# A change to a kernel

A Trainium2 kernel in raw Bass. Each change is traced through the code before it is run; then its result is given, and at the end why.

## The inputs

From the reference program:

~~~python
D_MODEL = 1024
BATCH = 1
SEQ = 1024
DEPTH = 1
DEC_BATCH = 8
DEC_SEQ = 1
PAST_LEN = 2048
PAGE_SIZE = 128
H_A = 8
HD_A = 64
D_A = H_A * HD_A
D_LORA_W = 64
D_LORA_A = 64
D_LORA_G = 128
GN_EPS = 64e-5
H_Q = 8
H_KV = 2
G_Q = H_Q // H_KV
HD_B = 64
D_B = H_Q * HD_B
WINDOW = 128
ATTN_BLOCK = 128
N_KEYS = 128
N_EXPERTS = N_KEYS * N_KEYS
PEER_HEADS = 8
PEER_DKEY = 256
PEER_HALF = PEER_DKEY // 2
PEER_TOPK = 16
PEER_BLOCK = 128
OFF_R = 0
OFF_K = OFF_R + D_A
OFF_V = OFF_K + D_A
OFF_WD = OFF_V + D_A
OFF_AD = OFF_WD + D_LORA_W
OFF_GD = OFF_AD + D_LORA_A
SHIFT_W = OFF_GD + D_LORA_G
OFF_Q = SHIFT_W
OFF_KB = OFF_Q + D_B
OFF_VB = OFF_KB + H_KV * HD_B
OFF_GA = OFF_VB + H_KV * HD_B
OFF_GB = OFF_GA + D_MODEL
D_IN = OFF_GB + D_MODEL
N_MOD = 6
LN_EPS = 1e-5
DEEPNORM_ALPHA = (2.0 * DEPTH) ** 0.25
DEEPNORM_BETA = (8.0 * DEPTH) ** -0.25
NEG_INF = -1e30
kernel_name = 'rwkv7_swa_sink_peer_deepnorm_step'
~~~

The reference program's inputs, by name, type and shape:

~~~text
x_prompt: float32 [1, 1024, 1024]
x_sample: float32 [8, 1, 1024]
state_wkv: float32 [1, 8, 8, 64, 64]
state_shift: float32 [1, 8, 1792]
cache_k_win: float32 [1, 8, 128, 2, 64]
cache_v_win: float32 [1, 8, 128, 2, 64]
c_prompt: float32 [1, 1024]
c_sample: float32 [8, 1024]
ln_in_g: float32 [1024]
ln_in_b: float32 [1024]
w_ada: float32 [1, 1024, 6144]
b_ada: float32 [1, 6144]
w_in: float32 [1, 1024, 4608]
mu_shift: float32 [1, 1792]
rwkv_w0: float32 [1, 512]
rwkv_w2: float32 [1, 64, 512]
rwkv_a0: float32 [1, 512]
rwkv_a2: float32 [1, 64, 512]
rwkv_g2: float32 [1, 128, 512]
rwkv_k_k: float32 [1, 512]
rwkv_k_a: float32 [1, 512]
rwkv_r_k: float32 [1, 8, 64]
rwkv_gn_g: float32 [1, 512]
rwkv_gn_b: float32 [1, 512]
attn_sinks: float32 [1, 8]
w_pa: float32 [1, 512, 1024]
w_pb: float32 [1, 512, 1024]
w_o: float32 [1, 1024, 1024]
ln1_g: float32 [1, 1024]
ln1_b: float32 [1, 1024]
peer_wq: float32 [1, 1024, 2048]
peer_sub_keys: float32 [1, 2, 128, 128]
peer_u: float32 [1, 16384, 1024]
peer_v: float32 [1, 16384, 1024]
ln2_g: float32 [1, 1024]
ln2_b: float32 [1, 1024]
~~~

## The kernel

This version passes the check below. Parts that the changes do not touch are left out, as marked.

~~~python
from contextlib import ExitStack
import concourse.bass as bass
from concourse import mybir
F32 = mybir.dt.float32
F32R = mybir.dt.float32r
BF16 = mybir.dt.bfloat16
U32 = mybir.dt.uint32
ALU = mybir.AluOpType
ACT = mybir.ActivationFunctionType
AX_X = mybir.AxisListType.X
P = 128
D = 1024
KD = D // P
# ... lines 14 to 32 left out
NKEY = 128
# ... lines 34 to 37 left out
    at = 0
# ... lines 39 to 43 left out
NCONST = _layout(CONST, [("ident", 128), ("mean", 128), ("iota", 128), ("iota16", 16), ("fold", 1 + NS), ("ones", 1),
# ... lines 45 to 68 left out
        self.tag, self.at, self.ns, self.before = tag, at, ns, before
# ... lines 70 to 79 left out
def kernel_program(nc, io):
    with ExitStack() as top:
# ... lines 82 to 99 left out
        consts = sb(top, "consts", [P, NCONST])
# ... lines 101 to 110 left out
        for s, n in enumerate(("dh", "dl")):
# ... lines 112 to 186 left out
def col(consts, name):
    at, n = CONST[name]
    return consts[:, at:at + n]
def vec(vecs, name, k=None):
    at, n = VEC[name]
# ... lines 192 to 195 left out
class Ada:
    def __init__(self, nc, sb, pb, sems, ph, consts, vecs, mod, c, slabs, first, count, tag):
        self.nc, self.consts, self.vecs, self.mod, self.c = nc, consts, vecs, mod, c
# ... lines 199 to 225 left out
    def turn(self, pe, n):
        pe.wait_ge(self.row_ready, n + 1)
        for j in range(2):
            mm = self.nc.tensor.matmul(self.turned_ps[:, n, j], self.row[:, n % 2, j * P:(j + 1) * P],
                                       col(self.consts, "fold"), start=True, stop=True)
# ... lines 231 to 238 left out
        at, size = 2 * self.first, 2 * self.count
# ... lines 240 to 333 left out
class Norm:
    def __init__(self, nc, sb, pb, sm, ph, consts, vecs, x, name):
        self.nc, self.consts, self.vecs, self.x, self.name = nc, consts, vecs, x, name
        self.mean = sb(ph, f"mean_{name}", [P, NT, TN])
# ... lines 338 to 347 left out
    def sums(self, out, src):
        for k in range(KD):
            mm = self.nc.tensor.matmul(out[:, 0:TN], col(self.consts, "mean"), src[:, k], start=k == 0, stop=k == KD - 1)
# ... lines 351 to 360 left out
    def copy(self, act, t):
        act.wait_ge(self.mean_summed, t + 2)
        self.nc.scalar.activation(self.mean[:, t], self.mean_ps[t % 2][:, 0:TN], ACT.Copy).then_inc(self.mean_ready, 1)
# ... lines 364 to 366 left out
    def root(self, act, t):
        act.wait_ge(self.var_summed, t + 2)
        self.nc.scalar.activation(self.rstd[:, t], self.var_ps[t % 2][:, 0:TN], ACT.Sqrt,
                                  bias=col(self.consts, "ln_eps")).then_inc(self.std_ready, 1)
    def centre(self, dve):
        for t in range(NT):
            dve.wait_ge(self.mean_ready, t + 2)
            self.nc.vector.tensor_tensor(self.tile(t), self.tile(t), self.mean[:, t].unsqueeze(1).to_broadcast([P, KD, TN]),
# ... lines 375 to 397 left out
        at = slice(TP // 2, TP // 2 + NS)
# ... lines 399 to 402 left out
def rwkv_inputs(nc, io, sb, pb, sems, consts, vecs, part, h, ya, ob, kt, kh, bh, vt, sgd, pc, w, w_loaded, x_stored, last, edge, beside,
# ... lines 404 to 410 left out
    for p in range(NP):
        uses += [("decay", p), ("rate", p)]
        for q, name in enumerate(("square", "bonus", None)):
            if p + 1 < NP:
                uses.append(("in", FIRST + 3 * (p + 1) + q))
            else:
                uses.append(("side", q))
            if name:
                uses.append((name, p))
    uses += [("side", q) for q in range(3, sides)]
    place = {u: i for i, u in enumerate(uses)}
# ... lines 422 to 428 left out
    with ExitStack() as ph:
        tag = part.tag
        w_small = sb(ph, f"w_small_{tag}", [P, NP, P])
        before = sb(ph, "before", [P, 14, NS]) if part.ns else None
# ... lines 433 to 451 left out
        with nc.Block(no_gpsimd_drain=True) as block:
# ... lines 453 to 494 left out
            def _(pe):
                def across(use, lhsT, src):
                    for t, tok in enumerate(tiles_of):
# ... lines 498 to 502 left out
                for use in uses:
# ... lines 504 to 511 left out
                    if what in ("in", "side"):
# ... lines 513 to 515 left out
                        for t, tok in enumerate(tiles_of):
# ... lines 517 to 528 left out
                    elif what == "square":
                        pe.wait_ge(sq_ready, n + 1)
                        across(use, col(consts, "headsum"), tmp)
                    else:
                        pe.wait_ge(rk_ready, n + 1)
                        across(use, col(consts, "headsum"), tmp)
# ... lines 535 to 596 left out
            def _(dve):
# ... lines 598 to 622 left out
                for p in range(NP):
# ... lines 624 to 626 left out
                    for q, dst in enumerate((ya, kh, vt)):
# ... lines 628 to 697 left out
        for at in products:
# ... lines 699 to 715 left out
def rwkv_scan(nc, io, sb, pb, sm, consts, part, h, ya, kt, kh, bh, vt, pc, state, beside, **_):
    NL = len(LEVELS)
    with ExitStack() as ph:
        tag = part.tag
        room = sb(ph, f"scan_room_{tag}", [P, SCAN_ROOM])
        at = [0]
# ... lines 722 to 758 left out
        def mask(name, n=NP):
            return col(consts, name).unsqueeze(1).to_broadcast([P, n, C])
# ... lines 761 to 790 left out
        with nc.Block(no_gpsimd_drain=True) as block:
            @block.gpsimd
            def _(pool):
# ... lines 794 to 804 left out
                def step(n, c, slot):
# ... lines 806 to 809 left out
                    for l, size in enumerate(LEVELS):
# ... lines 811 to 818 left out
            def _(pe):
                def heads(out, lhsT, rhs, start=True, stop=True):
                    for p in range(NP):
                        for half in halves:
                            mm = nc.tensor.matmul(out(p, half), lhsT(p, half), rhs(p, half), start=start, stop=stop)
                    return mm
                def of(t, *idx):
                    return lambda p, half: t[(half,) + idx + (p,)]
                def both(t):
                    return lambda p, r: t[r, p].rearrange("q a b -> q (a b)")
                def score(n, c, slot):
# ... lines 830 to 837 left out
                    for m, src in enumerate((vtc, bhc, khc)):
                        mm = heads(of(tok_ps, m), of(src), lambda p, r: col(consts, "ident64")[r])
# ... lines 840 to 996 left out
def rwkv_samples(nc, io, sb, pb, sems, consts, vecs, mod, part, c, ya, ob, kt, kh, bh, vt, sgd, beside, ws=None, x_at=None, **_):
    tag, TPH = part.tag, part.tp
    with ExitStack() as ph:
        if part.ns:
# ... lines 1001 to 1007 left out
            unit = col(consts, "ident64").unsqueeze(1).unsqueeze(1).to_broadcast([P, NP, NS, HD])
# ... lines 1009 to 1034 left out
        with nc.Block(no_gpsimd_drain=True) as block:
# ... lines 1036 to 1052 left out
            def _(pe):
                M = nc.tensor.matmul
                def sample_sums(way, p):
# ... lines 1056 to 1060 left out
                    M(bank[n % 2][:], col(consts, "headsum"), flat(src, p), start=True, stop=True).then_inc(rs_summed, 1)
                def mean(p):
                    if p >= 2:
                        pe.wait_ge(centred, p - 1)
                    M(wide[p % 2][:], col(consts, "headmean"), ya[:, p, 0:TPH], start=True, stop=True).then_inc(mean_summed, 1)
                def variance(p):
# ... lines 1067 to 1069 left out
                    M(wide[1][32 * p:32 * p + 32], col(consts, "headmean")[:, 0:P:4], square[:, p], start=True, stop=True)\
# ... lines 1071 to 1081 left out
                for p in range(NP):
                    mean(p)
# ... lines 1084 to 1107 left out
                M(some, col(consts, "headmean"), samples(ya), start=True, stop=True).then_inc(s_summed, 1)
# ... lines 1109 to 1115 left out
                M(some, col(consts, "headmean"), square_s[:], start=True, stop=True).then_inc(s_summed, 1)
# ... lines 1117 to 1129 left out
            def _(act):
# ... lines 1131 to 1138 left out
                S.activation(rstd[:], wide[1][:], ACT.Sqrt, bias=col(consts, "gn_eps")).then_inc(std_ready, 1)
# ... lines 1140 to 1146 left out
                S.activation(rstd_s[:], by_head, ACT.Sqrt, bias=col(consts, "gn_eps")).then_inc(s_std, 1)
# ... lines 1148 to 1234 left out
def attention(nc, io, sb, pb, sm, sems, consts, part, ob, early, beside, x_at=None, **_):
    tag, tp, t_all = part.tag, part.tp, part.t
    with ExitStack() as at:
# ... lines 1238 to 1245 left out
        with ExitStack() as ph:
# ... lines 1247 to 1267 left out
            with nc.Block(no_gpsimd_drain=True) as block:
# ... lines 1269 to 1310 left out
                def _(pe):
                    beside.tensor(pe, "attend")
                    kv_ready(pe)
                    for r, blocks in enumerate(rounds):
                        if r:
                            pe.wait_ge(v_taken, r)
                        for n, b in enumerate(blocks):
                            mm = nc.tensor.transpose(pt_ps[:, n, 0], vx[:, b * P:(b + 1) * P], col(consts, "ident"))
# ... lines 1319 to 1321 left out
                    def score(b):
                        if b:
                            pe.wait_ge(biased, b)
                        for kv, r in enumerate((slice(0, HD), slice(HD, P))):
# ... lines 1326 to 1329 left out
                    def values(b):
                        slot = b % 2
                        pe.wait_ge(exped, b * 9 + 8)
                        for half in range(2):
                            if b or half:
                                pe.wait_ge(p_taken, b * 2 + half)
                            else:
                                pe.wait_ge(v_taken, len(rounds))
                            for c in range(4):
                                for q in range(2):
                                    mm = nc.tensor.transpose(pt_ps[:, c, q], prob[slot][:, 4 * half + c, q * WIN:(q + 1) * WIN],
                                                             col(consts, "ident"))
# ... lines 1342 to 1352 left out
                        for c in range(NP):
                            mm = nc.tensor.transpose(ot_ps[:, c], o[:, c].rearrange("p a b -> p (a b)"), col(consts, "ident"))
# ... lines 1355 to 1363 left out
                def _(act):
                    S = nc.scalar
                    beside.scalar(act, "attend")
                    for r, blocks in enumerate(rounds):
# ... lines 1368 to 1376 left out
                    def values(b):
                        for half in range(2):
                            act.wait_ge(p_turned, b * 2 + half + 1)
                            if b and half == 0:
                                act.wait_ge(o_summed, b)
                            S.activation(prob_t[:, 4 * half:4 * half + 4], pt_ps[:], ACT.Copy).then_inc(p_taken, 1)
# ... lines 1383 to 1429 left out
def sample_attention(nc, io, sb, pb, sm, consts, q_all, k_new, v_new, kc, vc, rel, loaded, ob, tp):
    with ExitStack() as ph:
# ... lines 1432 to 1453 left out
        with nc.Block() as block:
# ... lines 1455 to 1464 left out
            def _(pe):
                M = nc.tensor.matmul
                pe.wait_ge(loaded, 48)
                for kv, r in enumerate(halves):
# ... lines 1469 to 1471 left out
                nc.tensor.transpose(v_ps[:], v_new, col(consts, "ident")).then_inc(pe_step, 1)
                pe.wait_ge(dve_step, 5)
                pe.wait_ge(act_step, 2)
                nc.tensor.transpose(s_ps[:, 0:WIN], s_t[:].rearrange(flat), col(consts, "ident"))
                M(s_ps[:, WIN:], prod[:].rearrange(flat), col(consts, "ones"), start=True, stop=True)\
                    .then_inc(pe_step, 1)
                pe.wait_ge(dve_step, 13)
                nc.tensor.transpose(pt_ps[:], s[:, 0:WIN], col(consts, "ident")[0:64, 0:64]).then_inc(pe_step, 1)
                nc.tensor.transpose(row_ps[:], s[:, WIN:], col(consts, "ident")[0:64, 0:64]).then_inc(pe_step, 1)
# ... lines 1481 to 1505 left out
            def _(dve):
# ... lines 1507 to 1513 left out
                for kv, r in enumerate(halves):
# ... lines 1515 to 1530 left out
                for kv, r in enumerate(halves):
                    step(V.tensor_tensor(ob[r, :, tp:].rearrange("p c b -> p b c"), part[r, :, kv], o_ps[r, :, kv], ALU.add))
def merge_stage(nc, io, sb, pb, sems, ph, part, ya, ob, mh, ml, early, x, x_back, beside):
# ... lines 1534 to 1536 left out
    half = sb(ph, f"merge_half_{tag}", [P, 2, 2, tn])
    whole = half[:, :, 0]
    ps = [[pb(ph, f"merge_ps{s}{q}_{tag}", [P, 512]) for q in range(2)] for s in range(SETS)]
    w, gate, w_loaded, g_loaded = early.w, early.gate, early.w_loaded, early.g_loaded
    w_free, summed, gates_ready, parts_ready, joined, high, low, x_scaled = sems(
        ph, *(f"{n}_{tag}" for n in (
            "wm_free", "merge_summed", "gates_ready", "merge_parts", "merge_joined", "merged_high", "merged_low", "x_scaled")))
    with nc.Block(no_gpsimd_drain=True) as block:
# ... lines 1545 to 1559 left out
        def _(pe):
            beside.tensor(pe, "merge", -1)
            for n, (m, t) in enumerate(ORDER):
# ... lines 1563 to 1566 left out
                for q, src in enumerate((ya, ob)):
# ... lines 1568 to 1573 left out
        def _(act):
            S = nc.scalar
            beside.scalar(act, "merge", -1)
            for n, (m, t) in enumerate(ORDER):
# ... lines 1578 to 1584 left out
                act.wait_ge(joined, n + 1)
# ... lines 1586 to 1589 left out
        def _(dve):
# ... lines 1591 to 1597 left out
            for n, (m, t) in enumerate(ORDER):
# ... lines 1599 to 1603 left out
                for q in range(2):
                    V.tensor_tensor(half[:, n % 2, q], gate[:, m % 2, q, part.tiles[t]], ps[n % SETS][q][:, 0:tn], ALU.mult)\
# ... lines 1606 to 1609 left out
                V.tensor_tensor(whole[:, n % 2], half[:, n % 2, 0], half[:, n % 2, 1], ALU.add).then_inc(joined, 1)
# ... lines 1611 to 1623 left out
class Output:
    def __init__(self, nc, io, sb, pb, sems, ph, consts, vecs, mod, part, x, mh, ml, hf, raw, o_loaded, at=None):
        self.nc, self.io, self.consts, self.vecs, self.mod, self.part = nc, io, consts, vecs, mod, part
# ... lines 1627 to 1630 left out
        else:
            self.high, self.low = (nc.alloc_sbuf_tensor_at(f"wo_{n}_{tag}", [P, 2, KD, P], F32R, offset=at + q * 8 * KD * P)
                                   for q, n in enumerate(("high", "low")))
# ... lines 1634 to 1639 left out
        (self.o_high, self.o_low, self.o_summed, self.joined, self.extra_ready, self.extra_added, self.mean_summed, self.centred,
# ... lines 1641 to 1660 left out
    def project(self, pe, n):
        part = self.part
        pe.wait_ge(self.o_low, n + 1)
        if n >= 2:
            pe.wait_ge(self.joined, n - 1)
        for t, tok in enumerate(part.tiles):
            for k in range(KD):
                for q, (w, v) in enumerate(((self.high, self.mh), (self.high, self.ml), (self.low, self.mh))):
# ... lines 1669 to 1671 left out
    def join(self, dve, n):
        V, x, part = self.nc.vector, self.x, self.part
        src = self.ps[n % 2]
# ... lines 1675 to 1680 left out
        for t, tok in enumerate(part.tiles):
# ... lines 1682 to 1684 left out
        ins.then_inc(self.joined, 1)
    def mean(self, pe, j):
        pe.wait_ge(self.joined, KD)
# ... lines 1688 to 1691 left out
        for k in range(KD):
            mm = self.nc.tensor.matmul(self.mean_ps[:, 0:self.size], col(self.consts, "mean"), self.tile(j)[:, k], start=k == 0, stop=k == KD - 1)
# ... lines 1694 to 1701 left out
    def variance(self, pe, j):
# ... lines 1703 to 1705 left out
        for k in range(KD):
            mm = self.nc.tensor.matmul(self.var_ps[:, 0:self.size], col(self.consts, "mean"), self.square(j)[:, k], start=k == 0, stop=k == KD - 1)
        mm.then_inc(self.var_summed, 1)
    def root(self, act, j):
        act.wait_ge(self.var_summed, j + 1)
        self.nc.scalar.activation(self.rstd[:, j], self.var_ps[:, 0:self.size], ACT.Sqrt, bias=col(self.consts, "ln_eps")).then_inc(self.rooted, 1)
# ... lines 1712 to 1723 left out
        at = j * self.size
# ... lines 1725 to 1730 left out
        at = self.part.at + j * self.size
        sp.wait_ge(self.scaled, (j + 1) * KD)
        sp.dma_start(self.io["x_saved"][:, :, at:at + self.size], self.tile(j)).then_inc(self.x_stored, 16)
def output_and_queries(nc, io, sb, pb, sems, consts, vecs, mod, ha, x_at, ya, ob, mix_at, early, keys, qt, keys_loaded, q_loaded, beside, **_):
# ... lines 1735 to 1738 left out
    with ExitStack() as ph:
        x = nc.alloc_sbuf_tensor_at("x_a", [P, KD, TS], F32, offset=x_at)
        raw, rows = (nc.alloc_sbuf_tensor_at(n, [P, 2, KD, P], F32, offset=x_at + 4 * KD * TS + q * 8 * KD * P)
                     for q, n in enumerate(("wq_raw", "rows")))
# ... lines 1743 to 1749 left out
        wh, wl = (nc.alloc_sbuf_tensor_at(f"wq_{n}", [P, 2, KD, P], F32R, offset=mix_at + q * 8 * KD * P) for q, n in enumerate(("high", "low")))
# ... lines 1751 to 1761 left out
        with nc.Block() as block:
# ... lines 1763 to 1799 left out
            def _(pe):
                def turn(i):
# ... lines 1802 to 1805 left out
                    for f in range(2):
                        if i >= 1:
                            pe.wait_ge(row_taken, 2 * i + f - 1)
                        for k in range(HALF):
                            mm = nc.tensor.transpose(row_ps[f][0:size, k], hf[:, f * HALF + k, at:at + size], col(consts, "ident"))
                        mm.then_inc(row_turned, 1)
                def query(n, t):
# ... lines 1813 to 1818 left out
                    for k in range(KD):
                        for q, (w, v) in enumerate(((wh, sh), (wh, sl), (wl, sh))):
# ... lines 1821 to 1826 left out
                o.mean(pe, 0)
                o.mean(pe, 1)
# ... lines 1829 to 1907 left out
def output_dense(nc, io, sb, pb, sems, consts, vecs, mod, ya, ob, mix_at, early, dh, dl, hf, beside, **_):
    part = PART_B
    HALF = KD // 2
    with ExitStack() as ph:
# ... lines 1912 to 1920 left out
        with nc.Block(no_gpsimd_drain=True) as block:
# ... lines 1922 to 1934 left out
            def _(pe):
# ... lines 1936 to 1940 left out
                o.mean(pe, 0)
                o.mean(pe, 1)
# ... lines 1943 to 1992 left out
V_SAMPLES = TSP
FF_STORES = 16 * 2 * GRP
class Sparse:
    def __init__(self, nc, io, sb, sems, ph, consts):
        self.nc, self.io, self.consts = nc, io, consts
# ... lines 1998 to 2028 left out
    def window(diag, t, half, rows):
        at = 2 * NS * t + NS * (1 - half) - t % rows
# ... lines 2031 to 2039 left out
    def gather_u(self, pool, n):
# ... lines 2041 to 2044 left out
        if n < U_SAMPLES:
# ... lines 2046 to 2048 left out
            index, axis = self.idx_u[:, i, k:k + 1], 0
        else:
# ... lines 2051 to 2057 left out
            index, axis = self.idx_sm[:, t:t + 1], 0
        self.nc.gpsimd.indirect_dma_start(self.u[:, n % RU], None, self.io["u_rows"],
                                          bass.IndirectOffsetOnAxis(ap=index, axis=axis)).then_inc(landed, 16)
    def gather_v(self, pool, n):
# ... lines 2062 to 2066 left out
        index = self.idx_v[:, n // P, t:t + 1] if n < V_SAMPLES else self.idx_sm[:, t:t + 1]
        self.nc.gpsimd.indirect_dma_start(self.v[:, n % RV], None, self.io["v"],
                                          bass.IndirectOffsetOnAxis(ap=index, axis=0)).then_inc(self.v_landed[n % RV], 16)
# ... lines 2070 to 2109 left out
    def turn(self, pe, i, ps):
        pe.wait_ge(self.weighed, i + 1)
        self.nc.tensor.transpose(ps, self.weight[:, i % 2], col(self.consts, "ident")).then_inc(self.w_turned, 1)
# ... lines 2113 to 2120 left out
    def combine(self, pe, g):
# ... lines 2122 to 2136 left out
        for half in range(2):
            for j in range(GRP):
                t = self.token(n + j)
                w = self.window(*((self.diag_sm, t, half, 2) if samples else (self.diag, t, half, NS)))
                mm = self.nc.tensor.matmul(self.ff_ps[32 * j:32 * j + 2 * NS], w,
                                           self.v[:, (n + j) % RV, half * 512:(half + 1) * 512],
                                           start=first and half == 0, stop=last and half == 1)
# ... lines 2144 to 2149 left out
    def store(self, sp, step):
        sp.wait_ge(self.ff_taken, step + 1)
        for j in range(GRP):
            at, size = (step * 32 + j * NS, NS) if step < SAMPLES * NSTEP else (TSP + 2 * j, 2)
            for half in range(2):
                row = 32 * j + half * NS
                sp.dma_start(self.io["ff_rows"][at:at + size, half * 512:(half + 1) * 512], self.ff[row:row + size])\
# ... lines 2157 to 2161 left out
        self.at = i * P if sparse else TS + i * P
        self.n = NS if self.samples else P
SELECT = [Kind(m, k == "S", i) for m, (k, i) in enumerate(
    [("S", 0), ("S", 1), ("S", 2), ("S", 3), ("D", 0), ("S", 4), ("D", 1), ("D", 2), ("D", 3)])]
NSEL = len(SELECT)
NQ = 2 * NH
BEATS = NQ + NKEY
# ... lines 2169 to 2178 left out
def gate_groups(i):
    out = []
    for n in range(NGRP + 2):
        g = i * NGRP + n
        if n < NGRP:
            out.append(("gates", g))
        if 0 < n <= NGRP:
            out.append(("sum_gates", g - 1))
        if n > 1:
            out.append(("take_gates", g - 2))
    return out
def selections():
    out, groups = [], []
    for kind in SELECT:
        for step in range(STEPS):
            out.append(("select", kind.m, step))
            if step == FINISH_STEP and kind.m:
                out.append(("finish", kind.m - 1))
# ... lines 2197 to 2202 left out
class Feed:
    LATENCY, DOT = 5.0, 1.32
    def __init__(self, interval):
# ... lines 2206 to 2212 left out
        self.now = 0.0
# ... lines 2214 to 2216 left out
        self.later = []
# ... lines 2218 to 2220 left out
    def after(self, at, e):
        self.later.append((at, len(self.later), e))
        self.later.sort()
    def flush(self, now, out, until=None):
        cost = 0.0
        while self.later and (self.later[0][0] <= now or (until and any(e[:2] in until for _, _, e in self.later))):
            e = self.later.pop(0)[2]
            out.append(e)
# ... lines 2229 to 2236 left out
    def take(self, now, out):
# ... lines 2238 to 2247 left out
        out.append(e)
        if e[0] == "select":
# ... lines 2250 to 2254 left out
            if m + 1 < NSEL:
                if step == FETCH_STEP:
                    self.after(end, ("query", m + 1, 0))
                if step == READ_STEP:
                    for at, what in enumerate((("scores", m + 1, 0), ("scores", m + 1, 1), ("query", m + 1, 1), ("wait",),
# ... lines 2260 to 2272 left out
    def issue(self, now, out):
        while True:
# ... lines 2275 to 2285 left out
            if v_ok and (not u_ok or self.nv <= self.nu - P - GRP):
                out.append(("gather_v", self.nv))
                self.v_at[self.nv] = self.dma + self.LATENCY
                self.nv += 1
            else:
                for _ in range(1 if self.nu < U_SAMPLES else 2):
                    out.append(("gather_u", self.nu))
                    self.u_at[self.nu] = self.dma + self.LATENCY
                    self.nu += 1
    def dots(self, now, out):
        if self.du < self.nu and self.u_at[self.du] <= now:
# ... lines 2297 to 2301 left out
            out.append(("dot", n))
# ... lines 2303 to 2312 left out
    def weights(self, now, out, turn=True):
        cost = self.flush(now, out)
        for i, (what, at) in list(self.stage.items()):
            if at <= now and ("weigh", i) not in [e for _, _, e in self.later]:
# ... lines 2317 to 2319 left out
                elif turn and self.gv * GRP >= i * P:
                    out.append(("turn_weights", i))
# ... lines 2322 to 2324 left out
    def groups(self, now, out):
        cost = 0.0
        while self.gv * GRP + GRP <= self.nv:
# ... lines 2328 to 2330 left out
            out.append(("combine", self.gv))
            self.gv += 1
            cost += 2.0
            if self.gv % 8 == 0 or self.gv * GRP == self.total_v:
                out.append(("take", self.step))
# ... lines 2336 to 2358 left out
    now = 0.0
# ... lines 2360 to 2380 left out
    feed.now = now + 45.0
# ... lines 2382 to 2400 left out
def plan_up(feed):
# ... lines 2402 to 2404 left out
    now = pe = feed.now
    piece = 0
    def pieces(now):
        nonlocal pe, piece
        low = 0.0
        while pe <= now and piece < BEATS * PIECES:
            b, q = divmod(piece, PIECES)
            if q == 0 and b + 3 < BEATS:
                out.append(("load_u", b + 3))
            if q == 1 and b + 2 < BEATS:
                out.append(("split_u", b + 2))
            if q == 2 and b + 2 < BEATS:
                out.append(("low_u", b + 2))
                low += LOW
            out.append(("piece", b, q))
            if q == 0 and b:
                out.append(("finish_u", b - 1))
# ... lines 2422 to 2425 left out
    while feed.main or piece < BEATS * PIECES or any(e[0] in ("exp", "turn", "turned") for _, _, e in feed.later):
# ... lines 2427 to 2439 left out
    out.append(("finish_u", BEATS - 1))
    feed.now = now
# ... lines 2442 to 2473 left out
class Select:
    FREE = 4 * (2 * NJ * NKEY + 3 * NJ * TOPK + NH * NSUM + 2 * NH * TOPK + 8 * NH * TOPK + NH * TOPK)
    def __init__(self, nc, sb, pb, sems, ph, consts, sparse, keys, qt, keys_loaded, q_loaded):
        self.nc, self.consts, self.sparse = nc, consts, sparse
        self.keys, self.qt, self.keys_loaded, self.q_loaded = keys, qt, keys_loaded, q_loaded
        at = nc.sbuf_base
        sb(ph, "align", [P, (-(at // 4)) % 8 + 8])
        self.at = nc.sbuf_base
# ... lines 2482 to 2518 left out
    def on_sync(self, sp, io, e):
        if e[0] == "query":
            _, m, half = e
            if m:
                sp.wait_ge(self.scored, 4 * m + 2 * half)
            kind = SELECT[m]
            dst = self.qt if m or not half else self.first_half
            sp.dma_start(dst[:, :, 0:kind.n], io["query_saved"][half * NH:(half + 1) * NH, :, kind.at:kind.at + kind.n]
# ... lines 2527 to 2536 left out
    def on_tensor(self, pe, e):
        nc = self.nc
        ident = col(self.consts, "ident")
# ... lines 2540 to 2569 left out
        S = self.nc.scalar
# ... lines 2571 to 2603 left out
    def steps(self, kind):
# ... lines 2605 to 2609 left out
        iota = col(self.consts, "iota16")[0:n].unsqueeze(1).unsqueeze(1).to_broadcast(wide)
# ... lines 2611 to 2643 left out
        for a0, a1, nb, at in ((0, AFIRST, TOPK, 0), (AFIRST, TOPK, AFIRST, EARLY)):
# ... lines 2645 to 2705 left out
        self.link(V.tensor_reduce(self.total[0:n, 0], self.slot[0:n, 2], AX_X, ALU.add))
        self.link(V.reciprocal(self.total[0:n, 1], self.total[0:n, 0]))
        share = self.total[0:n, 1].unsqueeze(2).to_broadcast([n, NH, TOPK])
        if not kind.sparse:
            V.tensor_tensor(self.slot[0:n, 2], self.slot[0:n, 2], share, ALU.mult).then_inc(self.slots_ready, 1)
            return
        flat = [self.slot[0:n, q].rearrange("p h k -> p (h k)") for q in range(2)]
        self.link(V.scalar_tensor_tensor(self.expert[0:n], flat[0], float(NKEY), flat[1], ALU.mult, ALU.add))
        if kind.samples:
            V.tensor_tensor(self.slot[0:n, 2], self.slot[0:n, 2], share, ALU.mult).then_inc(self.slots_ready, 1)
            return
        self.link(V.tensor_tensor(self.sparse.gate[:, kind.i].rearrange("p (h k) -> p h k", h=NH), self.slot[:, 2], share,
                             ALU.mult))
        self.link(V.tensor_copy(self.sparse.idx_u[:, kind.i], self.expert[:]))
        self.dve.sem_inc(self.sparse.idx_ready, 1)
        self.dve.sem_inc(self.slots_ready, 1)
    def take(self, kind):
        V = self.nc.vector
        self.dve.wait_ge(self.turned, kind.m + 1)
        if kind.samples:
            self.link(V.tensor_copy(self.sparse.idx_sm[:], self.flat_ps[:, 0:NS]))
            self.link(V.tensor_copy(self.sparse.gate_sm[:], self.flat_ps[:, 2 * P:2 * P + NS]))
        else:
# ... lines 2729 to 2734 stand in the diff
    with ExitStack() as ph:
        raw = start.raw
        uh = sb(ph, "u_high", [P, RING, KD, P], F32R)
        ul = sb(ph, "u_low", [P, RING, KD, P], F32R)
        hid = sb(ph, "hid", [P, 2, TDN])
        ps = [pb(ph, f"hid_ps{s}", [P, TDN]) for s in range(2)]
        slots = sb(ph, "slots", [P, 2, 3, P])
        first = sb(ph, "first", [P, 2, GRP, NKEY])
        second = sb(ph, "second", [P, 2, GRP, NKEY])
        gates = sb(ph, "gates", [P, 2, NKEY, GS])
        g_ps = [pb(ph, f"gates_ps{s}", [P, GRP, NKEY]) for s in range(2)]
        flat_ps = select.flat_ps
        (u_high, u_low, summed, finished, h0, h1, first_even, first_ready, second_ready, g_summed, g_taken, g0_stored, g1_stored) = sems(
            ph, "u_high_ready", "u_low_ready", "hid_summed", "hid_finished", "hid0_stored", "hid1_stored",
            "first_even", "first_ready", "second_ready", "gates_summed", "gates_taken", "gates0_stored", "gates1_stored")
        u_loaded, h_stored, g_stored = start.u_loaded, (h0, h1), (g0_stored, g1_stored)
        s_taken = select.s_taken
        with nc.Block(no_gpsimd_drain=True) as block:
            @block.sync
            def _(sp):
                for b in range(2):
                    sp.dma_start(raw[:, b], io["peer_wq"][b]).then_inc(u_loaded[b], 16)
                cuts = 0
                room_free = False
                def gates_back(stored):
                    nonlocal cuts
                    while room_free and cuts < GCUTS and Ahead.blocks(cuts).stop <= stored:
                        b = Ahead.blocks(cuts)
                        for n in (b.stop - 2, b.stop - 1):
                            sp.wait_ge(g_stored[n % 2], 16 * (n // 2 + 1))
                        sp.dma_start(ahead.g[0][:, b], io["gates"][:, b, 0:GLOAD]).then_inc(ahead.g_loaded[0], 16)
                        cuts += 1
                for e in order:
                    if e[0] == "load_u":
                        b = e[1]
                        if b >= 2:
                            sp.wait_ge(u_low, b - 1)
                        src = io["peer_wq"][b] if b < NQ else io["u"][b - NQ]
                        sp.dma_start(raw[:, b % 2], src).then_inc(u_loaded[b % 2], 16)
                    elif e[0] == "finish_u":
                        b = e[1]
# ... lines 2776 to 2782 stand in the diff
                                sp.wait_ge(h_stored[c % 2], 16 * ((NQ + c) // 2 + 1))
                                sp.dma_start(ahead.hid[:, c], io["hidden_saved"][c]).then_inc(ahead.h_loaded[c], 16)
                                sp.dma_start(ahead.v_raw[:, c], io["v"][c * NKEY:(c + 1) * NKEY]).then_inc(ahead.v_loaded[c], 16)
                    elif e[0] == "query":
                        _, m, half = e
                        if not SELECT[m].sparse:
                            for s in range(2):
                                sp.wait_ge(h_stored[s], 16 * (NQ // 2))
                        select.on_sync(sp, io, e)
                    elif e[0] == "take_gates" and e[1] % GB == GB - 1:
                        b = e[1] // GB
                        sp.wait_ge(g_taken, e[1] + 1)
                        sp.dma_start(io["gates"][:, b], gates[:, b % 2]).then_inc(g_stored[b % 2], 16)
                        gates_back(b)
                    else:
                        select.on_sync(sp, io, e)
                gates_back(TDN // GS)
                for s in range(2):
                    sp.wait_ge(h_stored[s], 16 * (BEATS // 2))
                for s in range(2):
                    sp.wait_ge(g_stored[s], 16 * (TDN // GS // 2))
            @block.gpsimd
# ... lines 2805 to 2875 left out
            def _(dve):
                V = nc.vector
                sparse.clear(dve)
                for e in order:
                    if e[0] == "gates":
# ... lines 2881 to 2887 left out
                        iota = col(consts, "iota")
                        at = g % NGRP * GRP
                        V.tensor_tensor(first[:, g % 2], iota.unsqueeze(1).to_broadcast([P, GRP, NKEY]),
                                        slots[:, d % 2, 0, at:at + GRP].unsqueeze(2).to_broadcast([P, GRP, NKEY]),
                                        ALU.is_equal).then_inc(first_even, 1)
                        V.tensor_tensor(second[:, g % 2], iota.unsqueeze(1).to_broadcast([P, GRP, NKEY]),
                                        slots[:, d % 2, 1, at:at + GRP].unsqueeze(2).to_broadcast([P, GRP, NKEY]),
                                        ALU.is_equal).then_inc(second_ready, 1)
                    elif e[0] == "low_u":
                        b = e[1]
                        dve.wait_ge(u_high, b + 1)
                        if b >= RING:
                            dve.wait_ge(summed, b - RING + 1)
                        V.tensor_tensor(ul[:, b % RING], raw[:, b % 2], uh[:, b % RING].bitcast(F32), ALU.subtract)\
                            .then_inc(u_low, 1)
                    else:
                        select.on_vector(dve, e)
GR = 2
PAIRS = NKEY // GR
KEPT = 6
BLOCKS = (6, 0, 1, 2, 7, 3, 4, 5)
TL = 256
# ... lines 2910 to 2915 stand in the diff
    now, feed.interval = feed.now, DOWN_INTERVAL
    later = []
    folded = 0
    out += [("load_v", 0), ("load_v", 1)]
    for c in range(GR):
        out += [("split_v", c), ("weigh_v", c), ("low_v", c), ("low_w", c), ("load_v", c + 2)]
    def ends(turn):
# ... lines 2923 to 2934 stand in the diff
                            later.append((at, ("end", t, stage)))
                            at += 2.5
                later.append((at, ("alpha",)))
        while later and later[0][0] <= now and (turn or later[0][1][0] != "fold"):
            out.append(later.pop(0)[1])
    def sparse_work(turn):
        nonlocal now
        ends(turn)
        while True:
            feed.issue(now, out)
            feed.weights(now, out, turn)
            now += feed.groups(now, out) * 0.95
            if not feed.dots(now, out):
                return
    for p in range(PAIRS):
        for q, block in enumerate(BLOCKS):
            if p + 1 < PAIRS and q in (1, 4):
                c = (p + 1) * GR + q // 4
                out += [("split_v", c), ("weigh_v", c)]
            if p + 1 < PAIRS and q in (2, 5):
                c = (p + 1) * GR + q // 4
                out += [("low_v", c), ("low_w", c)]
                if c + 2 < NKEY:
                    out.append(("load_v", c + 2))
            out.append(("piece", p, q, block))
            if q in (1, 5):
                out.append(("add", p, BLOCKS[q - 1]))
            now += POSITION
            sparse_work(q in (1, 2, 5, 6))
    while not feed.done() or later or folded <= SAMPLES:
        now += 1.0
        sparse_work(True)
    out += [("join", m) for m in BLOCKS]
# ... lines 2968 to 2970 left out
def peer_down(nc, io, sb, pb, sems, consts, vecs, mod, dh, dl, sparse, feed, ahead, start, select, keys_at, **_):
    order = plan_down(feed)
    fills = {}
    for e in order:
        if e[0] in ("turn_weights", "fold") or (e[0] == "piece" and e[3] >= KEPT):
            fills[e[:3]] = len(fills)
    with ExitStack() as ph:
# ... lines 2978 to 2994 left out
        (v_high, v_low, weighted, w_high, w_low, summed, taken, cleared, kept, last_summed,
         xs_loaded, xd_loaded, r0, r1, ff_turned, ff_scaled, ff_added, dense_scaled, joined, ln_mean, ln_centred, ln_squared, ln_var,
         ln_root, ln_inverted, ln_multiplied, ln_scaled, ln_scaled_act, y_stored) = sems(
            ph, "v_high", "v_low", "weighted",
            "w_high", "w_low", "turn_summed", "turn_taken", "acc_cleared", "pair_summed", "last_summed",
            "xs_loaded", "xd_loaded", "rows0_loaded", "rows1_loaded", "ff_turned", "ff_scaled", "ff_added", "dense_scaled", "joined",
# ... lines 3001 to 3008 left out
        def end_ps(t, half):
            n = ENDS[t][2]
            if t < SPARSE_ENDS:
                return sparse.ff_ps[:, t % 2 * TL:t % 2 * TL + n]
            return kept_ps[t % 2][:, half * TL:half * TL + n]
        with nc.Block(no_gpsimd_drain=True) as block:
# ... lines 3015 to 3063 left out
            def _(act):
                S = nc.scalar
                for e in order:
# ... lines 3067 to 3086 left out
                    elif e[0] == "alpha":
                        act.wait_ge(xd_loaded, 16)
                        for m in BLOCKS:
# ... lines 3090 to 3097 left out
                    elif e[0] == "end" and e[2] == 3:
# ... lines 3099 to 3102 left out
                        S.activation(rstd[:, t % 2, 0:ENDS[t][2]], end_ps(t, 1), ACT.Sqrt, bias=col(consts, "ln_eps")).then_inc(ln_root, 1)
# ... lines 3104 to 3111 left out
            def _(pe):
                for e in order:
                    if e[0] == "piece":
# ... lines 3115 to 3126 left out
                                mm = nc.tensor.matmul(ps[:], v[:, p % 2, r, m * P:(m + 1) * P], w[:, p % 2, r],
                                                      start=start and (whole or p == 0),
                                                      stop=stop and (whole or p == PAIRS - 1))
                        if whole:
                            mm.then_inc(summed, 1)
                        elif q == len(BLOCKS) - 1:
                            mm.then_inc(kept, 1)
                        elif p == PAIRS - 1:
                            mm.then_inc(last_summed, 1)
                    elif e[0] == "fold":
                        _, i, f = e
                        n = members(i)[1]
                        if fills[e[:3]]:
                            pe.wait_ge(taken, fills[e[:3]])
                        pe.wait_ge(r_loaded[i % 2], 16 * (i // 2 + 1))
                        for k in range(HALF):
                            mm = nc.tensor.transpose(turn_ps[:, k * P:k * P + n], rows[0:n, i % 2, f * HALF + k],
                                                     col(consts, "ident")[0:n, 0:n])
                        mm.then_inc(ff_turned, 1)
                    elif e[0] == "end" and e[2] in (0, 3):
                        t = e[1]
                        if e[2] == 0:
# ... lines 3149 to 3164 stand in the diff
                            pe.wait_ge(taken, fills[e[:3]])
                        sparse.turn(pe, e[1], turn_ps[:, 0:P])
                    elif e[0] == "combine":
                        sparse.combine(pe, e[1])
            @block.vector
            def _(dve):
                V = nc.vector
                for m in range(KD - KEPT):
                    V.memset(acc[:, m], 0.0).then_inc(cleared, 1)
                sums = kept_joined = 0
                for e in order:
                    if e[0] == "weigh_v":
                        c = e[1]
                        dve.wait_ge(h_loaded[c % 2], 16 * (c // 2 + 1))
                        if c % GLOAD == 0:
                            s = c // GLOAD
                            dve.wait_ge(g_loaded[s % 2], 16 * GCUTS * (s // 2 + 1))
                        if c >= 2:
                            dve.wait_ge(w_low, c - 1)
                        V.tensor_tensor(prod[:, c % 2].rearrange("p (b t) -> p b t", t=GS),
                                        hid[:, c % 2].rearrange("p (b t) -> p b t", t=GS),
                                        g[c // GLOAD % 2][:, :, c % GLOAD], ALU.mult).then_inc(weighted, 1)
# ... lines 3187 to 3212 left out
                    elif e[0] == "fold":
# ... lines 3214 to 3228 left out
                    elif e[0] == "join":
# ... lines 3230 to 3240 left out
                        V.scalar_tensor_tensor(xd[:, m], src, mod[:, GT_F + m, 0:1], xd[:, m], ALU.mult, ALU.add).then_inc(joined, 1)
                    elif e[0] == "end" and e[2] == 1:
# ... lines 3243 to 3245 left out
                        V.tensor_tensor(end_tile(t), end_tile(t), end_ps(t, 0).unsqueeze(1).to_broadcast([P, KD, n]), ALU.subtract)\
# ... lines 3247 to 3261 left out
def _consts():
# ... lines 3263 to 3265 left out
        at, n = CONST[name]
# ... lines 3267 to 3272 left out
    put("mean", np.full((P, P), 1.0 / D))
# ... lines 3274 to 3283 left out
    put("fold", np.arange(P)[:, None] % 32 == np.arange(1 + NS)[None, :])
# ... lines 3285 to 3305 left out
    for name, src in (("ln_in_g", "ln_in_g"), ("ln_in_b", "ln_in_b"), ("ln_1_g", "ln1_g"), ("ln_1_b", "ln1_b"),
                      ("ln_2_g", "ln2_g"), ("ln_2_b", "ln2_b"), ("b_ada", "b_ada"), ("mu", "mu_shift"),
                      ("w0", "rwkv_w0"), ("a0", "rwkv_a0"), ("k_k", "rwkv_k_k"), ("k_a", "rwkv_k_a"),
                      ("r_k", "rwkv_r_k"), ("gn_g", "rwkv_gn_g"), ("gn_b", "rwkv_gn_b")):
        at, n = VEC[name]
# ... lines 3311 to 3390 left out
~~~

## The check

Each version is built for the chip and then run in the instruction-level simulator with its race detector on. The run must end, and the outputs must be finite and agree with the reference within bounds. A version can fail by a data race, a semaphore race, a deadlock, NaN or inf, wrong values, a read of memory that it has not written, or a refusal by the build. The simulator fills memory that was never written with NaN and refuses most reads of bytes that still belong to an earlier tile.

## Change 1, to the kernel above

~~~diff
--- before.py
+++ after.py
@@ -2729,6 +2729,7 @@
             self.link(V.tensor_copy(self.sparse.idx_v[:, kind.i], self.flat_ps[:, 0:P]))
         self.dve.sem_inc(self.sparse.turned_ready, 1)
         self.dve.sem_inc(self.s_taken, 1)
+AHEAD_BEATS = 8
 def peer_up(nc, io, sb, pb, sems, consts, dh, dl, sparse, feed, ahead, start, select, **_):
     order = plan_up(feed)
     select.count(order)
@@ -2776,7 +2777,7 @@
                         sp.wait_ge(finished, b + 1)
                         dst = io["query_saved"][b, :, TS:T] if b < NQ else io["hidden_saved"][b - NQ]
                         sp.dma_start(dst, hid[:, b % 2]).then_inc(h_stored[b % 2], 16)
-                        if b == BEATS - 1:
+                        if b == BEATS - AHEAD_BEATS:
                             room_free = True
                             sp.wait_ge(select.slots_ready, NSEL)
                             for c in range(2):
@@ -2910,6 +2911,7 @@
 ENDS = (("s", 0, TL, 0), ("s", TL, TL, TL), ("s", TSP, NS, TSP), ("d", 0, TL, TS), ("d", TL, TL, TS + TL))
 SPARSE_ENDS = 3
 ON_DVE = 5
+FREE_BANKS = 1 + BLOCKS.index(1)
 def plan_down(feed):
     out = []
     POSITION = 1.42
@@ -2923,12 +2925,12 @@
         nonlocal folded
         while folded <= SAMPLES and feed.step >= (folded * NSTEP + NSTEP if folded < SAMPLES else SAMPLES * NSTEP + 1):
             later.append((now + 6.0, ("back", folded)))
-            later.append((now + 13.0, ("fold", folded, 0)))
-            later.append((now + 15.0, ("fold", folded, 1)))
+            later.append((now + 24.0, ("fold", folded, 0)))
+            later.append((now + 26.0, ("fold", folded, 1)))
             folded += 1
             if folded > SAMPLES:
                 later.append((now + 16.0, ("load_dense",)))
-                at = now + 18.0
+                at = now + 28.0
                 for group in ((0,), (1,), (2,)):
                     for stage in range(5):
                         for t in group:
@@ -3149,16 +3151,16 @@
                             pe.wait_ge(sparse.ff_taken, SAMPLES * NSTEP + 1)
                             if t < SPARSE_ENDS:
                                 pe.wait_ge(ff_added, 2 * (SAMPLES + 1))
-                            else:
-                                pe.wait_ge(joined, KD)
                             if 0 < t < SPARSE_ENDS:
                                 pe.wait_ge(ln_root, t)
                             src, half, done = end_tile(t), 0, ln_mean
                         else:
                             pe.wait_ge(ln_squared, t + 1)
                             src, half, done = square[:, t % 2, :, 0:ENDS[t][2]], 1, ln_var
-                        for k in range(KD):
-                            mm = nc.tensor.matmul(end_ps(t, half), col(consts, "mean"), src[:, k], start=k == 0, stop=k == KD - 1)
+                        for at, k in enumerate(BLOCKS):
+                            if e[2] == 0 and t >= SPARSE_ENDS:
+                                pe.wait_ge(joined, max(at + 1, FREE_BANKS))
+                            mm = nc.tensor.matmul(end_ps(t, half), col(consts, "mean"), src[:, k], start=at == 0, stop=at == KD - 1)
                         mm.then_inc(done, 1)
                     elif e[0] == "turn_weights":
                         if fills[e[:3]]:
~~~

### Trace

1. The diff, hunk by hunk.
 - `AHEAD_BEATS = 8` is a new module constant.
 - In the sync queue's `finish_u`, the trigger moves from `b == BEATS - 1` to `b == BEATS - AHEAD_BEATS`. It touches `room_free`, the wait on `select.slots_ready`, and the loads into `ahead.hid`, `ahead.v_raw` and, through `gates_back`, `ahead.g[0]`.
 - `FREE_BANKS = 1 + BLOCKS.index(1)` is new.
 - `plan_down` moves the folds from +13/+15 to +24/+26 and the sparse ends from +18 to +28.
 - On the tensor queue, `wait_ge(joined, KD)` for the dense ends goes. Both mean and variance loops run over `BLOCKS`, with `wait_ge(joined, max(at + 1, FREE_BANKS))` before each dense mean matmul. Banks: `kept_ps[0]` and `kept_ps[1]`. Data: `xd`.

2. Numbers for the beats. `NQ = 2 * NH` is 16 with 8 heads, and `BEATS = NQ + NKEY` is 144. The trigger therefore moves from b = 143 to b = 136. It is met once, since `finish_u` is emitted once per beat.

3. Are the early reads of `hidden_saved` of rows 0 and 1 written by then? c = 0 waits `h_stored[0]` for 16 * 9 = 144, and c = 1 waits `h_stored[1]` for 144. Beats 16 and 17 are the ninth stores of each parity. At b = 136 the even semaphore is heading for 16 * 69, so the waits are long met. The two `hid` slots make store b follow the release of slot b - 2. The writer's wait on `h_stored` is left out, but it is the same in both versions and orders the increments of one parity. Later stores go to other rows of `hidden_saved`. This closes.

4. Is the destination free at b = 136? The printed guard is `sp.wait_ge(select.slots_ready, NSEL)`, with NSEL = 9. Kind 8 is ("D", 3), so its increment is attached to `V.tensor_tensor(self.slot[0:n, 2], ...)`, the last step of the last selection. The operations before it go through `self.link`. All score, top-k and sum buffers have then been consumed. What still follows is the transpose of `slot` on the tensor queue. Under the old trigger `finished >= 144` would also have ordered that transpose if it stood before piece 143; now only `finished >= 137` does.

5. Does `slot` lie in the reused room? `FREE` counts 2 * NJ * NKEY, 3 * NJ * TOPK, NH * NSUM and several NH * TOPK terms. The allocation lines of `Select` and `Ahead` are left out, so the boundary cannot be read. A guard named for `slots_ready` rather than for the turn fits a room that leaves `slot` outside. It stays a residual risk for a data race.

6. Could the sync queue block for ever at b = 136? `finish_u(136)` is emitted with `("piece", 137, 0)`. By then `load_u` has been emitted to 140. `load_u(141)` comes after, so `low_u(141)` on VectorE cannot proceed while sync waits. If `finish` of kind 8 stood after `low_u(141)` in `order`, there would be a cycle: sync on `slots_ready`, VectorE on `u_high`, and that on the load of beat 141.

7. Where does that finish stand? It comes before all gate groups of the last kind. One group is two VectorE compares of GRP * NKEY elements. GRP * 32 rows of PSUM in `combine` suggests GRP = 4, thus 512 elements each. By the Trainium skill on VectorE, an fp32 `tensor_tensor` costs (N + 151)/0.96, about 0.69 us each. With 32 groups for 128 tokens that is about 44 us, plus the `low_u` work (1024 elements, about 1.2 us a beat) and sparse dots interleaved at `DOT = 1.32`. A beat is 24 matmuls of 512 columns, near 5 us when warm, plus gate sums and combines. Eight beats take some 40 to 50 us.

8. So the last finish falls before beat 136 if gate work and beats end together. The planner's costs and the step table are left out, and this cannot be fixed to the beat. The presence of `gates_back(b)` after `room_free` shows that gates may outlast the beats, which would narrow the margin. The question stays open, with deadlock its failure.

9. The new `gates_back` calls inside `take_gates`. At block b, store b has just been issued on `g_stored[b % 2]`. For stop = b the waits are on n = b - 2 and n = b - 1. Can store b's increments meet the wait for b - 2? `gates[:, b % 2]` can be refilled only after store b - 2 has completed, and sync then waits `g_taken` before it issues store b. So all 16 increments of b - 2 landed earlier. The Trainium skill's DMA page warns against two DMAs in flight on one semaphore; here the slot reuse keeps them apart. For n = b - 1 no later store of that parity has been issued. The read of `io["gates"][:, b, 0:GLOAD]` covers stored blocks only. The final `gates_back(TDN // GS)` finishes the remaining cuts, so `g_loaded[0]` still gets 16 * GCUTS. Closes.

10. The fold times. `later` is served from its head and is not sorted in the printed lines. Appends are back(+6), fold(+24), fold(+26), then for the last one load_dense(+16), ends(+28) and, behind them, alpha. load_dense now waits behind the folds; nothing orders it earlier by need. back i always precedes fold i, and back i + 1 is appended after both folds of i. `fills` is recomputed from `order`, and the fold waits `taken` for its own fill index, so a shifted fold still owns `turn_ps`. The drain loop runs `while ... later`, so no event is lost. Closes.

11. The dense ends. `BLOCKS = (6, 0, 1, 2, 7, 3, 4, 5)`, `BLOCKS.index(1)` = 2, `FREE_BANKS` = 3. Joins are emitted as `("join", m) for m in BLOCKS`, each with one `joined` increment on VectorE, which the skill gives as a strict FIFO.
 - at = 0, k = 6: waits 3, meaning blocks 6, 0 and 1 are joined.
 - at = 2, k = 1: waits 3.
 - at = 3, k = 2: waits 4. at = 4, k = 7: waits 5.
 - at = 7, k = 5: waits 8.
 Each `xd[:, k]` is read after its own join.

12. Are the banks free? t = 3 uses `kept_ps[1]`, t = 4 uses `kept_ps[0]`. Their readers as accumulators are the joins of blocks 1 and 0, both inside the first three. Later joins read `kept_ps[2..5]` or `acc`, so TensorE writes do not meet a VectorE read in one bank. `start=at == 0` clears the bank's bits; the other half is not an open group, because half 1 starts only after `ln_squared`. `stop=at == KD - 1` matches eight trips.

13. In-place centring of t = 3 follows `ln_mean`, after all eight matmuls, and stands behind the joins on VectorE. The variance loop over `BLOCKS` only permutes the sum. Sparse ends keep their waits. No increment target changes and no new wait on `joined` asks for more than the old `wait_ge(joined, KD)`, so no new cycle arises there.

14. Weighing. The tensor-queue change is closed by `max(at + 1, FREE_BANKS)`, the gate loads by the slot reuse, and the folds by list order. The riskiest new access is the early load into the selection's room, guarded by `sp.wait_ge(select.slots_ready, NSEL)`. Its two open points are a deadlock if the last selection falls too late and, less likely, a race with the last transpose of `slot`. The timing estimate favours the former closing, and the forecast is a pass with deadlock as the main alternative.

Verdict before the run: it passes the check (chance of passing: 71 in 100).

### Result

The version passed the check. It also gave the right result on a Trainium2 chip.

## Why change 1 passed

A near version failed with a data race:

~~~text
PsumBankConflict: PSUM bank conflict (core 0): PE WRITE(kept_ps1) and the earlier DVE READ(kept_ps1) both use PSUM bank 3, partitions 0-31, and nothing orders them: the earlier instruction is DVE instruction #4189 and engine PE is only synchronized with DVE instructions through #4187.
[cut]
~~~

From that version to this one:

~~~diff
--- before.py
+++ after.py
@@ -2912,4 +2912,5 @@
 SPARSE_ENDS = 3
 ON_DVE = 5
+FREE_BANKS = 1 + BLOCKS.index(1)
 def plan_down(feed):
     out = []
@@ -3159,5 +3160,5 @@
                         for at, k in enumerate(BLOCKS):
                             if e[2] == 0 and t >= SPARSE_ENDS:
-                                pe.wait_ge(joined, at + 1)
+                                pe.wait_ge(joined, max(at + 1, FREE_BANKS))
                             mm = nc.tensor.matmul(end_ps(t, half), col(consts, "mean"), src[:, k], start=at == 0, stop=at == KD - 1)
                         mm.then_inc(done, 1)
~~~

The easiest place to break is the dense mean. `end_ps(t, half)` returns `kept_ps[t % 2]`, so t = 3 writes `kept_ps[1]` and t = 4 writes `kept_ps[0]`. Those banks are also read on VectorE by the joins, which run in the order 6, 0, 1, 2, 7, 3, 4, 5. The old `pe.wait_ge(joined, KD)` covered all eight.

The new loop needs two things: `xd[:, k]` must be joined, and the destination bank must be free. `at + 1` gives the first. `FREE_BANKS` = 1 + 2 = 3 gives the second: blocks 6, 0 and 1 are joined before any mean matmul.

The near version waited only `at + 1`. Its first matmul for t = 3 needed `joined` >= 1, block 6 alone, while the join of block 1 could still be reading `kept_ps[1]`. The message names this: `PE WRITE(kept_ps1)` against `DVE READ(kept_ps1)` at DVE #4189, with PE synchronized only through #4187. With one VectorE instruction per increment, those are likely the joins of blocks 1 and 6. The join's `V.scalar_tensor_tensor(xd[:, m], src, ...)` is printed, but the lines that set its `src` are left out.

The deciding rule comes from the message and from the Trainium skill's PSUM page: accesses of two engines to one bank and quadrant must be ordered. That page says the chip does not arbitrate; no chip run of the near version is shown.

The trace in hindsight. No step that carries the verdict is shown false. Step 9 is wrong to call the `gates_back` calls inside `take_gates` new: the diff does not touch them, and only the earlier `room_free` lets them issue loads sooner. For the same reason their presence, which step 8 cites, says nothing about this change. Step 12 decided it, with the value 3 from step 11: the joins of blocks 0 and 1 lie within the first three, so both destination banks are free. Its words on what the later joins read rest partly on left-out lines.

Steps 4 to 8 rest on unprinted allocations, planner costs and a guessed `GRP`. The pass settles that the simulated run neither deadlocked nor raced at the early load; it does not confirm the timing estimate. Steps 3 and 9 rely on unprinted slot-reuse waits. Step 14 ranked the early load as riskiest, while the near run shows the fault one wait away in the dense mean, which step 12 had closed.

To carry over. When one wait for all the work is split into a wait per operand, check that each matmul still waits both for its operand and for the last reader of the PSUM bank it writes, since the consumption order can free that bank later than the first operand is ready.
